# A change to a kernel

A Trainium2 kernel in raw Bass. Each change is traced through the code before it is run; then its result is given, and at the end why.

## The inputs

From the reference program:

~~~python
D_MODEL = 1024
BATCH = 1
SEQ = 2048
DEPTH = 1
CHUNK = 64
NORM_EPS = 1e-6
POOL_WIDTH = D_MODEL // 4
POOL_WINDOWS = (2, 4, 8, 16)
POOL_GROUPS = len(POOL_WINDOWS)
POOL_GROUP_DIM = POOL_WIDTH // POOL_GROUPS
ATTN_HEAD_DIM = 64
ATTN_HEADS = D_MODEL // 256
ATTN_V_DIM = 2 * ATTN_HEAD_DIM
ATTN_QK_WIDTH = ATTN_HEADS * 2 * ATTN_HEAD_DIM
ATTN_V_WIDTH = ATTN_HEADS * ATTN_V_DIM
ROPE_THETA = 10000.0
Q_BLOCK = 128
SSM_WIDTH = D_MODEL // 4
SSM_GROUP_DIM = 16
SSM_GROUPS = SSM_WIDTH // SSM_GROUP_DIM
SSM_STATE = 64
DT_MIN = 0.001
DT_MAX = 0.1
IN_WIDTH = POOL_WIDTH + 2 * ATTN_QK_WIDTH + ATTN_V_WIDTH + SSM_WIDTH
N_BRANCHES = 3
MOE_GROUPS = 4
EXPERTS_PER_GROUP = 8
N_EXPERTS = MOE_GROUPS * EXPERTS_PER_GROUP
TOP_K_EXPERT = 2
EXPERT_FF = 512
MOE_BLOCK = 128
kernel_name = "hybrid_chunk_causal_pool_diffattn_s5_hmoe"
~~~

The reference program's inputs, by name, type and shape:

~~~text
x: float32 [1, 2048, 1024]
c: float32 [1, 1024]
positions: int32 [1, 2048]
ada_w: float32 [1, 1024, 6144]
ada_b: float32 [1, 6144]
norm1_g: float32 [1, 1024]
w_in: float32 [1, 1024, 2048]
pool_w: float32 [1, 4, 64, 64]
pool_scale: float32 [1, 256]
q_norm_g: float32 [1, 64]
k_norm_g: float32 [1, 64]
lambda_q1: float32 [1, 64]
lambda_k1: float32 [1, 64]
lambda_q2: float32 [1, 64]
lambda_k2: float32 [1, 64]
subln_g: float32 [1, 128]
lam_re: float32 [1, 16, 64]
lam_im: float32 [1, 16, 64]
log_dt: float32 [1, 16]
b_re: float32 [1, 16, 64, 16]
b_im: float32 [1, 16, 64, 16]
c_re: float32 [1, 16, 16, 64]
c_im: float32 [1, 16, 16, 64]
d_skip: float32 [1, 256]
glu_w: float32 [1, 256, 256]
glu_b: float32 [1, 256]
proj_a: float32 [1, 256, 1024]
proj_b: float32 [1, 512, 1024]
proj_c: float32 [1, 256, 1024]
gate_w: float32 [1, 1024, 3072]
gate_b: float32 [1, 3072]
w_out: float32 [1, 1024, 1024]
norm2_g: float32 [1, 1024]
router_g_w: float32 [1, 1024, 4]
router_g_b: float32 [1, 4]
router_e_w: float32 [1, 1024, 32]
router_e_b: float32 [1, 32]
moe_w1: float32 [1, 32, 1024, 512]
moe_w3: float32 [1, 32, 1024, 512]
moe_w2: float32 [1, 32, 512, 1024]
~~~

## The kernel

This version passes the check below. Parts that the changes do not touch are left out, as marked.

~~~python
import math
from contextlib import ExitStack
import numpy as np
import concourse.bass as bass
from concourse import mybir
F32 = mybir.dt.float32
F32R = mybir.dt.float32r
I32 = mybir.dt.int32
U32 = mybir.dt.uint32
ALU = mybir.AluOpType
ACT = mybir.ActivationFunctionType
AX = mybir.AxisListType.X
P = 128
T = 2048
D = 1024
KD = D // P
NT = T // P
# ... lines 18 to 34 left out
NE = 32
FF = 512
# ... lines 37 to 73 left out
        self.eng, self.sem, self.n = eng, sem, 0
# ... lines 75 to 79 left out
class Stage:
# ... lines 81 to 86 left out
    def sb(self, name, shape, dt=F32):
        return self.ctx.enter_context(self.nc.sbuf_tensor(f"{self.name}_{name}", shape, dt))
    def ps(self, name, shape):
        return self.ctx.enter_context(self.nc.psum_tensor(f"{self.name}_{name}", shape, F32))
# ... lines 91 to 98 left out
    def end(self):
# ... lines 100 to 119 left out
def stage_front(nc, g, h_hi, h_lo):
    XR, AR, W = 8, 3, 2 * D
    x_t = g["x"][0].rearrange("(t p) n -> p t n", p=P)
    with Stage(nc, "front") as s:
# ... lines 124 to 139 left out
        x_ready = [s.sem(f"x_ready{i}") for i in range(XR)]
# ... lines 141 to 191 left out
            def _(pool):
                nc.gpsimd.memset(eps[:], EPS).then_inc(q["eps_made"], 1)
                for i in range(NT):
                    if not on_dve(i):
                        pool.wait_ge(q["reduced"], i + 1)
                        nc.gpsimd.tensor_scalar(x[:, i % XR, :], x[:, i % XR, :], ss[:, i:i + 1], None, ALU.mult).then_inc(q["scaled_pool"], 1)
# ... lines 198 to 272 left out
def gate_plan():
    wanted = [7] * 4 + [5] * 4 + [3] * 8
    first, last = KD, 2 * KD
# ... lines 276 to 291 left out
def stage_attention(nc, g, h_hi, h_lo, late_hi, late_lo, wt):
    RING = 3
# ... lines 294 to 301 left out
    pairs = [(i, c, min(512, (i + 1) * P - c * 512), c == i // 4) for i in range(NT) for c in range(i // 4 + 1)]
# ... lines 303 to 307 left out
    with Stage(nc, "att") as s:
# ... lines 309 to 312 left out
        S = s.sb("S", [P, RING, 2, T])
# ... lines 314 to 317 left out
        raw, w_hi, w_lo = wt["raw"], wt["w_hi"], wt["w_lo"]
# ... lines 319 to 336 left out
        with nc.Block() as block:
# ... lines 338 to 387 left out
            def _(pe):
# ... lines 389 to 422 left out
                def gate(gn):
                    gu, k = gn // KD, gn % KD
                    c, tb = gu // 2, gu % 2
                    b, at = c % 2, slice(tb * 512, (tb + 1) * 512)
                    if k == 0 and tb == 0 and c >= 1:
                        pe.wait_ge(q["w_split"], c)
                    if k == 0 and gu >= 1:
                        pe.wait_ge(q["gate_placed"], gu)
                    pe.matmul(bank[7][:], w_hi[b][:, k, :], h_hi[:, k, at], start=k == 0, stop=False)
                    pe.matmul(bank[7][:], w_hi[b][:, k, :], h_lo[:, k, at], start=False, stop=False)
                    mm = pe.matmul(bank[7][:], w_lo[b][:, k, :], h_hi[:, k, at], start=False, stop=k == KD - 1)
                    if k == KD - 1:
                        mm.then_inc(q["gate_summed"], 1)
# ... lines 436 to 587 left out
            def _(dve):
                link = Chain(dve, q["dve_done"])
                def evacuate(h, p):
# ... lines 591 to 596 left out
                    for m in range(2):
                        dve.wait_ge(q["scored"], 2 * (NP * h + p) + m + 1)
                        to, frm = S[:, at, m, c * 512:c * 512 + width], bank[p % 2 * 2 + m][:, :width]
# ... lines 600 to 648 left out
                for h in range(HEADS):
# ... lines 650 to 680 left out
                    for c in range(4):
                        at = slice(c * 512, (c + 1) * 512)
                        slot = (NT * h + NT - 1) % RING
# ... lines 684 to 690 left out
    return {"raw": wt["raw"], "w_hi": wt["w_hi"] + [sb("gw_hi2", [P, KD, P], F32R, ctx)],
            "w_lo": wt["w_lo"] + [sb("gw_lo2", [P, KD, P], F32R, ctx)],
            "out": sb("gate_out", [P, 2, 512], ctx=ctx),
            "gb": sb("gate_gb", [P, 3 * KD], ctx=ctx),
            "gbt": sb("gate_gbt", [P, 8], ctx=ctx)}
class GateFill:
    def __init__(self, nc, g, sems, tiles, h_hi, h_lo, c0, count, ring, last=False):
        self.nc, self.g, self.tiles, self.h_hi, self.h_lo = nc, g, tiles, h_hi, h_lo
        self.c0, self.count, self.ring, self.last = c0, count, ring, last
# ... lines 700 to 711 left out
        sp.dma_start(self.tiles["raw"][:], src[:, :, bass.ds((self.c0 + j) * P, P)]).then_inc(self.raw_ready, 16)
# ... lines 713 to 721 left out
        at = slice(T // 2 + u % 2 * 512, T // 2 + u % 2 * 512 + 512)
# ... lines 723 to 738 left out
        self.nc.scalar.copy(self.tiles["w_hi"][b][:].rearrange("p k n -> p (k n)"),
                            self.tiles["raw"][:].rearrange("p k n -> p (k n)")).then_inc(self.w_high, 1)
# ... lines 741 to 743 left out
        self.nc.gpsimd.tensor_tensor(self.tiles["w_lo"][b][:].rearrange("p k n -> p (k n)"), self.tiles["raw"][:].rearrange("p k n -> p (k n)"),
                                     self.tiles["w_hi"][b][:].rearrange("p k n -> p (k n)").bitcast(F32), ALU.subtract).then_inc(self.w_split, 1)
# ... lines 746 to 763 left out
        pe.matmul(self.bank[u % 2][:], self.tiles["w_hi"][b][:, k, :], high[:, k, :], start=k == 0, stop=False)
        pe.matmul(self.bank[u % 2][:], self.tiles["w_hi"][b][:, k, :], low[:, k, :], start=False, stop=False)
        mm = pe.matmul(self.bank[u % 2][:], self.tiles["w_lo"][b][:, k, :], high[:, k, :], start=False, stop=k == KD - 1)
        if k == KD - 1:
            mm.then_inc(self.summed, 1)
def stage_pool(nc, g, uc, tiles, h_hi, h_lo):
    with Stage(nc, "pooling") as s:
# ... lines 771 to 776 left out
        first = s.sb("first", [P, 2, 16])
# ... lines 778 to 813 left out
            def _(pool):
                nc.gpsimd.memset(pw[:], 0.0).then_inc(zeroed, 1)
                pool.wait_ge(small, 16 * 6)
                fill.take_bias(pool)
                for j in range(3):
                    fill.lower(pool, j)
# ... lines 820 to 836 left out
            def _(act):
                fill.higher(act, 0)
                act.wait_ge(small, 16 * 6)
                for n in range(8):
                    c, tb = n // TB, n % TB
                    if tb == 0:
                        for u in range(3 * c, 3 * c + 3):
                            fill.out(act, u)
                    act.wait_ge(mixed, n + 1)
                    at = slice(tb * 512, (tb + 1) * 512)
                    nc.scalar.activation(ya[:, c, at], bank[n % 2][:], ACT.Copy, scale=ps_col[:, c:c + 1]).then_inc(placed, 1)
                    act.wait_ge(placed, n + 1)
                    nc.scalar.copy(ya_hi[:, c, at], ya[:, c, at]).then_inc(y_high, 1)
# ... lines 850 to 879 left out
def stage_ssm(nc, g, uc, ycT, tiles, h_hi, h_lo):
    GU = 4
    LEVELS = (SC - 1).bit_length()
    with Stage(nc, "ssm") as s:
# ... lines 884 to 906 left out
        RJ, R, ucp, U = (ycT[:].rearrange("p a n -> p (a n)")[:, i * 1024:(i + 1) * 1024] for i in range(4))
        RJ = RJ.rearrange("p (a b n) -> p a b n", a=2, b=GU)
        R = R.rearrange("p (a b n) -> p a b n", a=2, b=GU)
        ucp = ucp.rearrange("p (a b n) -> p a b n", a=2, b=GU)
        U = U.rearrange("p (b n) -> p b n", b=GU)
# ... lines 912 to 943 left out
            def _(pool):
                fill_set.take_bias(pool)
                for j in range(4):
                    fill_set.lower(pool, j)
# ... lines 948 to 1061 left out
        with nc.Fori(0, GROUPS // GU) as turn:
            fill = GateFill(nc, g, fill_set, tiles, h_hi, h_lo, turn * 3 + 7, 3, 1)
            with nc.Block() as block:
                mine = bass.ds(turn * GU, GU)
                @block.sync
                def _(sp):
                    for u in range(6):
                        fill.store(sp, u)
                    fill.wait_all(sp)
                @block.gpsimd
                def _(pool):
                    fill.take_bias(pool)
                    for j in range(3):
                        fill.lower(pool, j)
# ... lines 1076 to 1136 left out
                def _(pe):
# ... lines 1138 to 1182 left out
                    for f in range(2):
                        for gi in range(GU):
                            to = bank[4 + f][:, gi * P:(gi + 1) * P]
# ... lines 1186 to 1219 left out
            def _(pool):
                fill_end.take_bias(pool)
                for j in range(4):
                    fill_end.lower(pool, j)
# ... lines 1224 to 1321 left out
    return {"raw": sb("w_raw", [P, KD, P]),
            "w_hi": [sb(f"w_hi{b}", [P, KD, P], F32R) for b in range(2)],
            "w_lo": [sb(f"w_lo{b}", [P, KD, P], F32R) for b in range(2)]}
def stage_project(nc, g, h_hi, h_lo, wt):
# ... lines 1326 to 1336 left out
    raw, w_hi, w_lo = wt["raw"], wt["w_hi"], wt["w_lo"]
# ... lines 1338 to 1340 left out
    with Stage(nc, "project") as s:
# ... lines 1342 to 1361 left out
        with nc.Block() as block:
# ... lines 1363 to 1425 left out
            def _(pool):
                nc.gpsimd.memset(eps[:], EPS).then_inc(q["biased"], 1)
                nc.gpsimd.memset(half_pi[:], math.pi / 2).then_inc(q["biased"], 1)
                pool.wait_ge(q["small"], 16 * 5)
                nc.gpsimd.tensor_scalar(gcol[:, 0:1], gcol[:, 0:1], DH ** -0.5, None, ALU.mult).then_inc(q["biased"], 1)
# ... lines 1431 to 1475 left out
            def _(act):
                def split(c):
                    act.wait_ge(q["raw_ready"], 16 * (c + 1))
                    if c >= 2:
                        act.wait_ge(q["summed"], TB * (c - 1))
                    nc.scalar.copy(w_hi[c % 2][:].rearrange("p k n -> p (k n)"), raw[:].rearrange("p k n -> p (k n)")).then_inc(q["w_high"], 1)
# ... lines 1482 to 1523 left out
            def _(dve):
                link = Chain(dve, q["dve_done"])
                def split(c):
                    dve.wait_ge(q["w_high"], c + 1)
                    nc.vector.tensor_tensor(w_lo[c % 2][:].rearrange("p k n -> p (k n)"), raw[:].rearrange("p k n -> p (k n)"),
                                            w_hi[c % 2][:].rearrange("p k n -> p (k n)").bitcast(F32), ALU.subtract).then_inc(q["w_split"], 1)
# ... lines 1530 to 1540 left out
                def finish_row(r):
                    to = acc[r % 2][0:1, :]
# ... lines 1543 to 1598 left out
def stage_merge_out(nc, g, lg):
    NU = KD * TB
    PIECES = 2 * KD
    RAW = 8
# ... lines 1603 to 1608 left out
    with Stage(nc, "out") as s:
        w_hi, w_lo = s.sb("w_hi", [P, KD, D], F32R), s.sb("w_lo", [P, KD, D], F32R)
        y_hi = [s.sb(f"y_hi{b}", [P, KD, 512], F32R) for b in range(2)]
        y_lo = [s.sb(f"y_lo{b}", [P, KD, 512], F32R) for b in range(2)]
        raw = s.sb("raw", [P, RAW, 512])
# ... lines 1614 to 1622 left out
        def load_piece(sp, n):
            nh, k = (n % PIECES) // KD, n % KD
# ... lines 1625 to 1633 left out
        def piece_high(act, n):
            nh, k = (n % PIECES) // KD, n % KD
            act.wait_ge(raw_ready[n % RAW], 16 * (n // RAW + 1))
            nc.scalar.copy(w_hi[:, k, at512(nh)], raw[:, n % RAW, :]).then_inc(q["w_high"], 1)
        def piece_low(dve, n):
            nh, k = (n % PIECES) // KD, n % KD
# ... lines 1640 to 1642 left out
        with ExitStack() as first:
            sg = first.enter_context(nc.sbuf_tensor("out_sg", [P, 3, 3, 512], F32))
            mx = first.enter_context(nc.sbuf_tensor("out_mx", [P, 2, 512], F32))
            mx_hi = first.enter_context(nc.sbuf_tensor("out_mx_hi", [P, 2, 512], F32R))
            mx_lo = first.enter_context(nc.sbuf_tensor("out_mx_lo", [P, 2, 512], F32R))
            with nc.Block() as block:
# ... lines 1649 to 1692 left out
                def _(pe):
                    for m in range(NU):
# ... lines 1695 to 1700 left out
                        for br, (k0, kn) in enumerate(ks):
                            to = bank[(m % 2) * 3 + br]
# ... lines 1703 to 1733 left out
                def _(dve):
# ... lines 1735 to 1740 left out
                    for m in range(NU):
                        gate = [sg[:, m % 3, br, :] for br in range(3)]
                        to, ps = mx[:, m % 2, :], [bank[(m % 2) * 3 + br][:] for br in range(3)]
# ... lines 1744 to 1764 left out
        RX = 3
# ... lines 1766 to 1768 left out
        h2 = s.sb("h2", [P, 2, D])
# ... lines 1770 to 1777 left out
        x_ready = [s.sem(f"x_ready{i}") for i in range(RX)]
        x1_stored = [s.sem(f"x1_stored{i}") for i in range(RX)]
        h2_stored = [s.sem("h2_stored0"), s.sem("h2_stored1")]
        with nc.Block() as block:
# ... lines 1782 to 1810 left out
            def _(pe):
                def product(i, nh):
# ... lines 1813 to 1818 left out
                    to = bank[(i % 2) * 2 + nh]
# ... lines 1820 to 1826 left out
                def turn(i):
                    pe.wait_ge(q["shifted"], i + 1)
                    for half in range(2):
                        if i >= 1:
                            pe.wait_ge(q["placed"], 2 * (i - 1) + half + 1)
# ... lines 1832 to 1865 left out
            def _(dve):
# ... lines 1867 to 1870 left out
                def add(i):
                    dve.wait_ge(x_ready[i % RX], 16 * (i // RX + 1))
                    for nh in range(2):
                        dve.wait_ge(q["summed"], 2 * i + nh + 1 if i >= 2 else (2 * nh + i + 1))
                        if i >= 1:
                            dve.wait_ge(q["x1_made"], i)
                        nc.vector.tensor_tensor(t[:, at512(nh)], bank[(i % 2) * 2 + nh][:], rows[:, 0, at512(nh)], ALU.mult).then_inc(q["added"], 1)
                    dve.wait_ge(q["added"], 2 * i + 2)
                    nc.vector.tensor_tensor(x[:, i % RX, :], x[:, i % RX, :], t[:], ALU.add).then_inc(q["x1_made"], 1)
                def scale(i):
# ... lines 1881 to 1885 left out
                    nc.vector.scalar_tensor_tensor(h2[:, i % 2, :], x[:, i % RX, :], ss[:, i:i + 1], rows[:, 2, :], ALU.mult, ALU.mult).then_inc(q["scaled"], 1)
# ... lines 1887 to 1891 left out
            def _(pool):
                nc.gpsimd.memset(wr[:], 0.0).then_inc(q["zeroed"], 1)
                pool.wait_ge(q["small"], 80)
                for i in range(NT):
                    pool.wait_ge(q["scaled"], i + 1)
                    nc.gpsimd.tensor_tensor(h2[:, i % 2, :], h2[:, i % 2, :], rows[:, 1, :], ALU.add).then_inc(q["shifted"], 1)
            @block.scalar
            def _(act):
# ... lines 1900 to 1904 left out
                for i in range(NT + 2):
                    if i < NT:
# ... lines 1907 to 1911 left out
                        nc.scalar.activation(ss[:, i:i + 1], ss[:, i:i + 1], ACT.Sqrt, scale=1.0 / D, bias=eps[:]).then_inc(q["rooted"], 1)
                    if 1 <= i <= NT:
                        j = i - 1
                        for half in range(2):
                            act.wait_ge(q["turned"], 2 * j + half + 1)
                            if j >= 2:
                                act.wait_ge(q["routed"], j - 1)
                            nc.scalar.copy(h2T[:, j % 2, half * 4:half * 4 + 4, :], bank[4 + half][:].rearrange("p (a n) -> p a n", n=P)).then_inc(q["placed"], 1)
# ... lines 1920 to 1922 left out
                        nc.scalar.copy(lt[:, j % 2, :], bank[6][0:36, (j % 2) * P:(j % 2 + 1) * P]).then_inc(q["moved"], 1)
                    if i >= 2:
                        j = i - 2
                        act.wait_ge(q["returned"], j + 1)
                        nc.scalar.copy(lg[:, j, :], bank[7][:, 0:36]).then_inc(q["logged"], 1)
        s.end()
def stage_route(nc, g, r, lg):
    NB = 72
    with Stage(nc, "route") as s:
# ... lines 1932 to 1937 left out
        idx = s.sb("idx", [P, NT, 8], U32)
# ... lines 1939 to 1948 left out
        at = s.sb("at", [P, 2, NT], I32)
# ... lines 1950 to 1954 left out
        blk = s.sb("blk", [1, 96])
# ... lines 1956 to 1959 left out
        with nc.Block() as block:
            @block.sync
            def _(sp):
                sp.dma_start(rb[:, 0:4], g["router_g_b"].broadcast_to([P, 4])).then_inc(q["small"], 16)
                sp.dma_start(rb[:, 4:36], g["router_e_b"].broadcast_to([P, 32])).then_inc(q["small"], 16)
            @block.scalar
            def _(act):
                act.wait_ge(q["shifted"], 1)
                nc.scalar.activation(eg[:], eg[:], ACT.Exp).then_inc(q["exped"], 1)
                act.wait_ge(q["diffed"], 1)
                nc.scalar.activation(sm[:], sm[:], ACT.Exp).then_inc(q["exped2"], 1)
            @block.tensor
            def _(pe):
                pe.wait_ge(q["counted"], 1)
                m = M[:].rearrange("p t e -> p (t e)")
                pe.matmul(pa[:], const(g, "before"), m, start=True, stop=True).then_inc(q["ranked"], 1)
                pe.matmul(pb[:], const(g, "ones"), m, start=True, stop=True).then_inc(q["ranked"], 1)
            @block.gpsimd
            def _(pool):
                nc.gpsimd.memset(zero[:], 0.0).then_inc(q["zeroed"], 1)
                pool.wait_ge(q["zeroed"], 1)
                pool.dma_start(g["slots"].rearrange("(p b) a -> p (b a)", p=P), zero[:]).then_inc(q["scattered"], 16)
                pool.wait_ge(q["scattered"], 16)
                pool.wait_ge(q["ready"], 1)
                for a in range(2):
                    for t in range(NT):
                        pool.indirect_dma_start(out=g["slots"], out_offset=bass.IndirectOffsetOnAxis(ap=scat[:, a, t:t + 1], axis=0),
                                                in_=tok[:, t:t + 1], in_offset=None).then_inc(q["scattered"], 16)
                pool.wait_ge(q["scattered"], 16 * (1 + 2 * NT))
                pool.dma_start(r["slot_tok"][:], g["slots"].rearrange("(p b) a -> p (b a)", p=P)).then_inc(q["scattered"], 16)
                pool.wait_ge(q["scattered"], 16 * (2 + 2 * NT))
            @block.vector
            def _(dve):
# ... lines 1993 to 2002 left out
                tt(eg[:], gl, over(gm[:], [P, NT, 4]), ALU.subtract).then_inc(q["shifted"], 1)
# ... lines 2004 to 2011 left out
                for t in range(NT):
                    link(nc.vector.max(top[:, t, :], em[:, t, :]))
                    link(nc.vector.max_index(idx[:, t, :], top[:, t, :], em[:, t, :]))
                dve.wait_ge(q["exped"], 1)
                link(nc.vector.tensor_reduce(gm[:], eg[:], AX, ALU.add))
                tt(sm[:], top[:, :, 1], top[:, :, 0], ALU.subtract).then_inc(q["diffed"], 1)
# ... lines 2018 to 2022 left out
                for a in range(2):
                    link(nc.vector.tensor_copy(ef[:, a, :], idx[:, :, a]))
                    link(tt(O[:, a], const(g, "iota").unsqueeze(1).broadcast_to([P, NT, NE]), over(ef[:, a, :], [P, NT, NE]), ALU.is_equal))
# ... lines 2026 to 2036 left out
                frm, to = e0, e1
                for lv in range(5):
                    by = 1 << lv
                    link(nc.vector.tensor_copy(to[:, :by], frm[:, :by]))
                    link(tt(to[:, by:], frm[:, by:], frm[:, :NE - by], ALU.add))
                    frm, to = to, frm
                ends, starts = frm, to
                link(tt(starts[:], ends[:], nb[:], ALU.subtract))
                link(ts(starts[:], starts[:], float(P), None, ALU.mult))
                link(tt(rank[:], pa[:].rearrange("p (t e) -> p t e", e=NE), pre[:, 0:NT, :], ALU.add))
                link(tt(rank[:], rank[:], starts[:].unsqueeze(1).broadcast_to([P, NT, NE]), ALU.add))
# ... lines 2048 to 2056 left out
                nc.vector.memset(nb[:], 0.0).then_inc(q["ready"], 1)
                link(tt(cmp[:], ends[0:1, :].unsqueeze(1).broadcast_to([1, 96, NE]),
                        const(g, "blk")[0:1, :].unsqueeze(2).broadcast_to([1, 96, NE]), ALU.is_le))
                link(nc.vector.tensor_reduce(blk[:], cmp[:], AX, ALU.add))
                link(ts(blk[:], blk[:], float(NE - 1), None, ALU.min))
                link(nc.vector.tensor_copy(r["blk"][0:1, 0:96], blk[:]))
                link(nc.vector.tensor_copy(r["blk"][0:1, 96:96 + NE], ends[0:1, :]))
                link(ts(r["blk"][0:1, 128:129], r["blk"][0:1, 96 + NE - 1:96 + NE], 1, None, ALU.arith_shift_right))
        s.end()
def stage_experts(nc, g, r):
    w1, w3 = (g[n][0].rearrange("e (k p) n -> e p k n", p=P) for n in ("moe_w1", "moe_w3"))
# ... lines 2068 to 2087 stand in the diff
        x_ready = [s.kept_sem("x_ready0"), s.kept_sem("x_ready1")]
# ... lines 2089 to 2094 stand in the diff
                def load(e, u, src, c0, k, sem):
                    sp.dma_start(W[:, u * SLOT + c0:u * SLOT + c0 + W13].rearrange("p (k n) -> p k n", k=k),
                                 src[bass.ds(e, 1)].rearrange("a p k n -> p (a k) n")).then_inc(sem[u], 16)
                def load_13(e, u):
                    load(e, u, w1, 0, KD, w13_ready)
                    load(e, u, w3, W13, KD, w13_ready)
                def load_2(e, u):
                    load(e, u, w2, 2 * W13, KF, w2_ready)
                for u in range(2):
                    load_13(u, u)
                    load_2(u, u)
                    sp.wait_ge(w13_ready[u], 32)
                    sp.sem_inc(q["w13_arrived"], 1)
                    sp.wait_ge(w2_ready[u], 16)
                    sp.sem_inc(q["w2_arrived"], 1)
# ... lines 2110 to 2142 stand in the diff
                def turn_x(b, n, par):
                    pe.wait_ge(x_ready[par], n * 16 + 16)
                    for half in range(2):
                        for j in range(4):
# ... lines 2147 to 2197 stand in the diff
                    act.wait_ge(q["y_placed"], b * 2 + 4)
                    act.dma_start(g["ybuf"][bass.ds(b * P, P), :], y[:, par, :]).then_inc(stored[par], 16)
                count = pairs(act)
# ... lines 2201 to 2241 stand in the diff
    x1_t = g["x1"].rearrange("(t p) n -> p t n", p=P)
    o_t = g["out"][0].rearrange("(t p) n -> p t n", p=P)
    with Stage(nc, "comb") as s:
        row = s.sb("row", [P, D])
        x = s.sb("x", [P, U, D])
        ya = [[s.sb(f"y{a}{i}", [P, D]) for i in range(U)] for a in range(2)]
        idx = s.sb("idx", [P, 2, U], U32)
        wt = s.sb("wt", [P, 2, U])
        small, copied, weighted, summed, scaled, done, stored = (s.sem(n) for n in "small copied weighted summed scaled done stored".split())
        x_ready = [s.sem(f"x_ready{i}") for i in range(U)]
        y_ready = [s.kept_sem(f"y_ready{i}") for i in range(U)]
        with nc.Block() as block:
            @block.sync
            def _(sp):
                sp.dma_start(row[:], g["rows"][3:4, :].broadcast_to([P, D])).then_inc(small, 16)
                sp.wait_ge(small, 16)
        s.end()
        with nc.Fori(0, NT // U) as turn:
            with nc.Block() as block:
                @block.sync
                def _(sp):
                    for i in range(U):
                        sp.dma_start(x[:, i, :], x1_t[:, bass.ds(turn * U + i, 1), :].rearrange("p a n -> p (a n)")).then_inc(x_ready[i], 16)
                    for i in range(U):
                        sp.wait_ge(done, i + 1)
                        sp.dma_start(o_t[:, bass.ds(turn * U + i, 1), :].rearrange("p a n -> p (a n)"), x[:, i, :]).then_inc(stored, 16)
                    sp.wait_ge(stored, 16 * U)
                @block.gpsimd
                def _(pool):
                    nc.gpsimd.tensor_copy(idx[:], r["dest"][:, :, bass.ds(turn * U, U)]).then_inc(copied, 1)
                    pool.wait_ge(copied, 1)
                    for i in range(U):
                        for a in range(2):
                            pool.indirect_dma_start(out=ya[a][i][:], out_offset=None, in_=g["ybuf"],
                                                    in_offset=bass.IndirectOffsetOnAxis(ap=idx[:, a, i:i + 1], axis=0)).then_inc(y_ready[i], 16)
                @block.scalar
                def _(act):
                    nc.scalar.copy(wt[:], r["wt"][:, :, bass.ds(turn * U, U)]).then_inc(weighted, 1)
                    act.wait_ge(weighted, 1)
                    for i in range(U):
                        act.wait_ge(y_ready[i], turn * 32 + 32)
                        nc.scalar.activation(ya[0][i][:], ya[0][i][:], ACT.Copy, scale=wt[:, 0, i:i + 1]).then_inc(scaled, 1)
                @block.vector
                def _(dve):
                    for i in range(U):
                        dve.wait_ge(scaled, i + 1)
                        dve.wait_ge(x_ready[i], 16)
                        a, b = ya[0][i][:], ya[1][i][:]
                        nc.vector.scalar_tensor_tensor(a, b, wt[:, 1, i:i + 1], a, ALU.mult, ALU.add).then_inc(summed, 1)
                        dve.wait_ge(summed, 3 * i + 1)
                        nc.vector.tensor_tensor(a, a, row[:], ALU.mult).then_inc(summed, 1)
                        dve.wait_ge(summed, 3 * i + 2)
                        nc.vector.tensor_tensor(x[:, i, :], x[:, i, :], a, ALU.add).then_inc(summed, 1)
                        dve.wait_ge(summed, 3 * i + 3)
                        dve.sem_inc(done, 1)
            s.end()
INPUTS = ("x c positions ada_w ada_b norm1_g w_in pool_w pool_scale q_norm_g k_norm_g lambda_q1 lambda_k1 lambda_q2 lambda_k2 "
          "subln_g lam_re lam_im log_dt b_re b_im c_re c_im d_skip glu_w glu_b proj_a proj_b proj_c gate_w gate_b w_out norm2_g "
          "router_g_w router_g_b router_e_w router_e_b moe_w1 moe_w3 moe_w2").split()
def program(nc, g):
    g["rows"] = nc.dram_tensor("rows", (4, D), F32, kind="Internal").ap()
# ... lines 2303 to 2310 left out
    for n in ("x1", "h2"):
        g[n] = nc.dram_tensor(n, (T, D), F32, kind="Internal").ap()
    g["slots"] = nc.dram_tensor("slots", (P * 72, 1), U32, kind="Internal").ap()
    g["ybuf"] = nc.dram_tensor("ybuf", (NB_OUT * P, D), F32, kind="Internal").ap()
    with ExitStack() as keep:
        def sb(name, shape, dt=F32, ctx=keep):
            return ctx.enter_context(nc.sbuf_tensor(name, shape, dt))
# ... lines 2318 to 2322 left out
        with ExitStack() as halves:
# ... lines 2324 to 2326 left out
            with nc.sbuf_tensor("h_lo1", [P, KD, T // 2], F32R) as h_lo1:
                stage_front(nc, g, h_hi, [h_lo, h_lo1])
                wt = weight_tiles(lambda name, shape, dt=F32: weight_room.enter_context(nc.sbuf_tensor(name, shape, dt, side="right")))
                stage_project(nc, g, h_hi, [h_lo, h_lo1], wt)
            stage_attention(nc, g, h_hi[0], h_lo, late_hi, late_lo, wt)
        with ExitStack() as mixers:
            h_hi = [late_hi, sb("late1_hi", [P, KD, 512], F32R, mixers)]
            h_lo = [late_lo, sb("late1_lo", [P, KD, 512], F32R, mixers)]
            uc = sb("uc", [P, 2, T], ctx=mixers)
            tiles = gate_tiles(sb, mixers, wt)
            stage_pool(nc, g, uc, tiles, h_hi, h_lo)
            ycT = sb("ycT", [P, 2, T], ctx=mixers)
            stage_ssm(nc, g, uc, ycT, tiles, h_hi, h_lo)
        weight_room.close()
# ... lines 2341 to 2351 stand in the diff
    import numpy as _np
    import concourse.bacc as _bacc
    from concourse.bass_utils import run_bass_kernel_spmd as _run
    nc = _bacc.Bacc("TRN2", target_bir_lowering=False, num_devices=1)
    arrays, g = {}, {}
    for name in INPUTS:
        a = _np.ascontiguousarray(inputs[name])
        arrays[f"in_{name}"] = a
        g[name] = nc.dram_tensor(f"in_{name}", a.shape, mybir.dt.from_np(a.dtype), kind="ExternalInput").ap()
    pack = constant_pack()
    arrays["const_pack"] = pack
    g["const_pack"] = nc.dram_tensor("const_pack", pack.shape, F32, kind="ExternalInput").ap()
    g["out"] = nc.dram_tensor("out", (1, T, D), F32, kind="ExternalOutput").ap()
# ... lines 2365 to 2367 left out
~~~

## The check

Each version is built for the chip and then run in the instruction-level simulator with its race detector on. The run must end, and the outputs must be finite and agree with the reference within bounds. A version can fail by a data race, a semaphore race, a deadlock, NaN or inf, wrong values, a read of memory that it has not written, or a refusal by the build. The simulator fills memory that was never written with NaN and refuses most reads of bytes that still belong to an earlier tile.

## Change 1, to the kernel above

~~~diff
--- before.py
+++ after.py
@@ -2068,20 +2068,25 @@
     w2 = g["moe_w2"][0].rearrange("e (k p) n -> e p k n", p=P)
     KF = FF // P
     W13, SLOT = KD * FF, 3 * KD * FF
+    R, PW, P13, P2 = 8, 1024, 8, 4
+    ON_POOL = (2, 6, 9, 11)
     h2 = g["h2"]
+    def slot(odd, p):
+        return (p if odd else p + 4) % R
     with Stage(nc, "moe") as s:
         W = s.sb("W", [P, 2 * SLOT])
+        w_hi, w_lo = s.sb("w_hi", [P, R, PW], F32R), s.sb("w_lo", [P, R, PW], F32R)
         x = [s.sb(f"x{i}", [P, D]) for i in range(2)]
         idx = [s.sb(f"idx{i}", [P, 1], U32) for i in range(2)]
-        xT = s.sb("xT", [P, 2, KD, P])
+        xT_hi, xT_lo = s.sb("xT_hi", [P, 2, KD, P], F32R), s.sb("xT_lo", [P, 2, KD, P], F32R)
         sg, hm = s.sb("sg", [P, FF]), s.sb("hm", [P, FF])
-        hT = s.sb("hT", [P, KF, P])
+        hT_hi, hT_lo = s.sb("hT_hi", [P, KF, P], F32R), s.sb("hT_lo", [P, KF, P], F32R)
         y = s.sb("y", [P, 2, D])
         xb = [s.ps(f"xb{i}", [P, 512]) for i in range(2)]
         h1b, h3b, htb = s.ps("h1b", [P, 512]), s.ps("h3b", [P, 512]), s.ps("htb", [P, 512])
         yb = [s.ps(f"yb{i}", [P, 512]) for i in range(2)]
-        names = ("w13_arrived w2_arrived block_done idx_copied x_turned x_placed h_summed gated silued hidden h_turned h_placed "
-                 "y_placed go gathering finished").split()
+        names = ("w13_arrived w2_arrived w13_high w2_high w13_low_dve w13_low_pool w2_low_dve w2_low_pool used idx_copied x_turned x_high x_split "
+                 "gated silued hidden h_turned h_high h_split y_placed go gathering finished").split()
         q = {n: s.sem(n) for n in names}
         w13_ready = [s.sem("w13_ready0"), s.sem("w13_ready1")]
         w2_ready = [s.sem("w2_ready0"), s.sem("w2_ready1")]
@@ -2089,6 +2094,10 @@
         stored = [s.sem("stored0"), s.sem("stored1")]
         def pairs(eng):
             return eng.value_load(r["blk"][0:1, 128:129], min_val=NE // 2, max_val=32)
+        def expert(eng, b):
+            return eng.value_load(r["blk"][0:1, bass.ds(b, 1)], min_val=0, max_val=NE - 1)
+        def raw(e, p):
+            return W[:, bass.ds((e % 2) * SLOT + p * PW, PW)]
         with nc.Block() as block:
             @block.sync
             def _(sp):
@@ -2110,33 +2119,20 @@
                 with sp.Fori(1, NE // 2) as i:
                     for u in range(2):
                         end = sp.value_load(r["blk"][0:1, bass.ds(i * 2 + (96 + u - 2), 1)], min_val=1, max_val=64)
-                        sp.wait_ge(q["h_summed"], end * 2)
+                        sp.wait_ge(q["w13_low_dve"], end * 6)
+                        sp.sem_inc(q["go"], 1)
+                        sp.wait_ge(q["w13_low_pool"], end * 2)
                         sp.sem_inc(q["go"], 1)
                         load_13(i * 2 + u, u)
-                        sp.wait_ge(q["block_done"], end)
+                        sp.wait_ge(q["w2_low_dve"], end * 2)
+                        sp.sem_inc(q["go"], 1)
+                        sp.wait_ge(q["w2_low_pool"], end * 2)
                         sp.sem_inc(q["go"], 1)
                         load_2(i * 2 + u, u)
                         sp.wait_ge(w13_ready[u], i * 32 + 32)
                         sp.sem_inc(q["w13_arrived"], 1)
                         sp.wait_ge(w2_ready[u], i * 16 + 16)
                         sp.sem_inc(q["w2_arrived"], 1)
-            @block.gpsimd
-            def _(pool):
-                def gather(b, n, par):
-                    pool.wait_ge(q["x_turned"], b + 1)
-                    nc.gpsimd.tensor_copy(idx[par][:], r["slot_tok"][:, bass.ds(b, 1)]).then_inc(q["idx_copied"], 1)
-                    pool.wait_ge(q["idx_copied"], b + 1)
-                    pool.sem_inc(q["gathering"], 1)
-                    pool.indirect_dma_start(out=x[par][:], out_offset=None, in_=h2,
-                                            in_offset=bass.IndirectOffsetOnAxis(ap=idx[par][:, 0:1], axis=0)).then_inc(x_ready[par], 16)
-                count = pairs(pool)
-                gather(0, 0, 0)
-                gather(1, 0, 1)
-                with pool.Fori(0, count) as i:
-                    for b, par in ((i * 2 + 2, 0), (i * 2 + 3, 1)):
-                        gather(b, i + 1, par)
-                pool.wait_ge(x_ready[1], count * 16 + 16)
-                pool.sem_inc(q["finished"], 1)
             @block.tensor
             def _(pe):
                 ident = const(g, "ident")
@@ -2147,51 +2143,86 @@
                             k = half * 4 + j
                             mm = pe.transpose(xb[half][:, j * P:(j + 1) * P], x[par][:, k * P:(k + 1) * P], ident)
                     mm.then_inc(q["x_turned"], 1)
-                def products_13(b, par, e):
-                    pe.wait_ge(q["x_placed"], b * 2 + 2)
-                    pe.wait_ge(q["w13_arrived"], e + 1)
-                    base = (e % 2) * SLOT
-                    for hb, c0 in ((h1b, 0), (h3b, W13)):
-                        for k in range(KD):
-                            mm = pe.matmul(hb[:], xT[:, par, k, :], W[:, bass.ds(base + (c0 + k * FF), FF)], start=k == 0, stop=k == KD - 1)
-                        mm.then_inc(q["h_summed"], 1)
+                def products_13(b, par):
+                    pe.wait_ge(q["x_split"], b * 2 + 2)
+                    for p in range(P13):
+                        if p in ON_POOL:
+                            pe.wait_ge(q["w13_low_pool"], b * 2 + (ON_POOL.index(p) + 1))
+                        else:
+                            pe.wait_ge(q["w13_low_dve"], b * 6 + (p + 1 - sum(a < p for a in ON_POOL)))
+                        at = slot(par, p) if par is not None else p
+                        for j in range(2):
+                            k, cols_ = p % 4 * 2 + j, slice(j * FF, (j + 1) * FF)
+                            to, first, last = h1b if p < 4 else h3b, k == 0, k == KD - 1
+                            n = par or 0
+                            pe.matmul(to[:], xT_hi[:, n, k, :], w_hi[:, at, cols_], start=first, stop=False)
+                            pe.matmul(to[:], xT_hi[:, n, k, :], w_lo[:, at, cols_], start=False, stop=False)
+                            mm = pe.matmul(to[:], xT_lo[:, n, k, :], w_hi[:, at, cols_], start=False, stop=last)
+                        mm.then_inc(q["used"], 1)
                 def turn_h(b):
                     pe.wait_ge(q["hidden"], b + 1)
                     for k in range(KF):
                         mm = pe.transpose(htb[:, k * P:(k + 1) * P], hm[:, k * P:(k + 1) * P], ident)
                     mm.then_inc(q["h_turned"], 1)
-                def product_2(b, e):
-                    pe.wait_ge(q["h_placed"], b + 1)
+                def product_2(b, odd):
+                    pe.wait_ge(q["h_split"], b + 1)
                     pe.wait_ge(q["y_placed"], b * 2 + 2)
-                    pe.wait_ge(q["w2_arrived"], e + 1)
-                    base = (e % 2) * SLOT + 2 * W13
-                    for nh in range(2):
-                        for k in range(KF):
-                            mm = pe.matmul(yb[nh][:], hT[:, k, :], W[:, bass.ds(base + (k * D + nh * 512), 512)], start=k == 0, stop=k == KF - 1)
-                    mm.then_inc(q["block_done"], 1)
-                def expert(b):
-                    return pe.value_load(r["blk"][0:1, bass.ds(b, 1)], min_val=0, max_val=NE - 1)
+                    for k in range(KF):
+                        p = P13 + k
+                        if p in ON_POOL:
+                            pe.wait_ge(q["w2_low_pool"], b * 2 + (ON_POOL.index(p) - 1))
+                        else:
+                            pe.wait_ge(q["w2_low_dve"], b * 2 + (k // 2 + 1))
+                        at = slot(odd, p)
+                        for nh in range(2):
+                            cols_ = slice(nh * 512, nh * 512 + 512)
+                            pe.matmul(yb[nh][:], hT_hi[:, k, :], w_hi[:, at, cols_], start=k == 0, stop=False)
+                            pe.matmul(yb[nh][:], hT_hi[:, k, :], w_lo[:, at, cols_], start=False, stop=False)
+                            mm = pe.matmul(yb[nh][:], hT_lo[:, k, :], w_hi[:, at, cols_], start=False, stop=k == KF - 1)
+                        mm.then_inc(q["used"], 1)
                 count = pairs(pe)
                 pe.sem_inc(q["x_turned"], 2)
                 turn_x(0, 0, 0)
-                products_13(0, 0, expert(0))
+                products_13(0, None)
                 turn_x(1, 0, 1)
                 turn_h(0)
                 with pe.Fori(0, count) as i:
                     for b, par in ((i * 2 + 1, 1), (i * 2 + 2, 0)):
-                        products_13(b, par, expert(b))
+                        products_13(b, par)
                         turn_x(b + 1, i + 1, 1 - par)
-                        product_2(b - 1, expert(b - 1))
+                        product_2(b - 1, par)
                         turn_h(b)
-                product_2(count * 2, expert(count * 2))
+                product_2(count * 2, 1)
             @block.scalar
             def _(act):
+                def high_13(b, par, e, ps, first=False):
+                    act.wait_ge(q["w13_arrived"], e + 1)
+                    for p in ps:
+                        if not first:
+                            act.wait_ge(q["used"], b * 12 + (p + 1 - 12))
+                        at = p if first else slot(par, p)
+                        nc.scalar.copy(w_hi[:, at, :], raw(e, p)).then_inc(q["w13_high"], 1)
+                def high_2(b, odd, e):
+                    act.wait_ge(q["w2_arrived"], e + 1)
+                    for k in range(KF):
+                        act.wait_ge(q["used"], b * 12 + (k + 9))
+                        nc.scalar.copy(w_hi[:, slot(odd, P13 + k), :], raw(e, P13 + k)).then_inc(q["w2_high"], 1)
                 def place_x(b, par):
                     act.wait_ge(q["x_turned"], b + 3)
                     for half in range(2):
-                        nc.scalar.copy(xT[:, par, half * 4:half * 4 + 4, :], xb[half][:].rearrange("p (a n) -> p a n", n=P)).then_inc(q["x_placed"], 1)
+                        nc.scalar.copy(xT_hi[:, par, half * 4:half * 4 + 4, :], xb[half][:].rearrange("p (a n) -> p a n", n=P)).then_inc(q["x_high"], 1)
+                def gate(b, first=False):
+                    if first:
+                        act.wait_ge(q["used"], 4)
+                    else:
+                        act.wait_ge(q["used"], b * 12)
+                        act.wait_ge(q["hidden"], b)
+                    nc.scalar.activation(sg[:], h1b[:], ACT.Sigmoid).then_inc(q["gated"], 1)
+                def place_h(b):
+                    act.wait_ge(q["h_turned"], b + 1)
+                    nc.scalar.copy(hT_hi[:].rearrange("p k n -> p (k n)"), htb[:]).then_inc(q["h_high"], 1)
                 def place_y(b, n, par):
-                    act.wait_ge(q["block_done"], b + 1)
+                    act.wait_ge(q["used"], b * 12 + 20)
                     act.wait_ge(stored[par], n * 16 + 16)
                     for nh in range(2):
                         nc.scalar.copy(y[:, par, nh * 512:(nh + 1) * 512], yb[nh][:]).then_inc(q["y_placed"], 1)
@@ -2201,41 +2232,126 @@
                 act.sem_inc(q["y_placed"], 2)
                 for par in range(2):
                     act.sem_inc(stored[par], 16)
+                high_13(0, 0, expert(act, 0), range(4), first=True)
                 place_x(0, 0)
-                act.wait_ge(q["h_summed"], 1)
-                nc.scalar.activation(sg[:], h1b[:], ACT.Sigmoid).then_inc(q["gated"], 1)
+                high_13(0, 0, expert(act, 0), range(4, 8), first=True)
+                e = expert(act, 1)
+                high_13(1, 1, e, range(0, 4))
+                gate(0, True)
+                high_13(1, 1, e, range(4, 8))
                 place_x(1, 1)
+                place_h(0)
                 with act.Fori(0, count) as i:
                     for b, par in ((i * 2 + 1, 1), (i * 2 + 2, 0)):
-                        act.wait_ge(q["h_summed"], b * 2 + 1)
-                        act.wait_ge(q["hidden"], b)
-                        nc.scalar.activation(sg[:], h1b[:], ACT.Sigmoid).then_inc(q["gated"], 1)
+                        high_2(b - 1, par, expert(act, b - 1))
+                        gate(b)
+                        e = expert(act, b + 1)
+                        high_13(b + 1, 1 - par, e, range(0, 4))
                         place_x(b + 1, 1 - par)
+                        high_13(b + 1, 1 - par, e, range(4, 8))
                         place_y(b - 1, i, 1 - par)
+                        place_h(b)
+                act.wait_ge(q["w13_low_dve"], count * 12 + 12)
+                act.wait_ge(q["w13_low_pool"], count * 4 + 4)
+                e = expert(act, count * 2)
+                for k in range(KF):
+                    nc.scalar.copy(w_hi[:, slot(1, P13 + k), :], raw(e, P13 + k)).then_inc(q["w2_high"], 1)
                 place_y(count * 2, count, 0)
                 act.wait_ge(stored[0], count * 16 + 32)
                 act.wait_ge(stored[1], count * 16 + 16)
                 act.sem_inc(q["finished"], 1)
             @block.vector
             def _(dve):
-                def hidden(b, first=False):
+                def low_13(b, par, e, ps, first=False):
+                    for p in ps:
+                        if p not in ON_POOL:
+                            dve.wait_ge(q["w13_high"], b * 8 + (p + 1))
+                            at = p if first else slot(par, p)
+                            nc.vector.tensor_tensor(w_lo[:, at, :], raw(e, p), w_hi[:, at, :].bitcast(F32), ALU.subtract).then_inc(q["w13_low_dve"], 1)
+                def low_2(b, odd, e):
+                    for k in (0, 2):
+                        at = slot(odd, P13 + k)
+                        dve.wait_ge(q["w2_high"], b * 4 + (k + 1))
+                        nc.vector.tensor_tensor(w_lo[:, at, :], raw(e, P13 + k), w_hi[:, at, :].bitcast(F32), ALU.subtract).then_inc(q["w2_low_dve"], 1)
+                def split_x(b, par):
+                    for half in range(2):
+                        dve.wait_ge(q["x_high"], b * 2 + (half + 1))
+                        at = xT_hi[:, par, half * 4:half * 4 + 4, :]
+                        nc.vector.tensor_tensor(xT_lo[:, par, half * 4:half * 4 + 4, :], xb[half][:].rearrange("p (a n) -> p a n", n=P),
+                                                at.bitcast(F32), ALU.subtract).then_inc(q["x_split"], 1)
+                def silu(b, first=False):
                     dve.wait_ge(q["gated"], b + 1)
                     if not first:
                         dve.wait_ge(q["h_turned"], b)
                     nc.vector.tensor_tensor(hm[:], sg[:], h1b[:], ALU.mult).then_inc(q["silued"], 1)
+                def hidden(b, first=False):
                     dve.wait_ge(q["silued"], b + 1)
-                    dve.wait_ge(q["h_summed"], b * 2 + 2)
+                    dve.wait_ge(q["used"], 8 if first else b * 12 + 4)
                     nc.vector.tensor_tensor(hm[:], hm[:], h3b[:], ALU.mult).then_inc(q["hidden"], 1)
-                def place_h(b):
-                    dve.wait_ge(q["h_turned"], b + 1)
-                    nc.vector.tensor_copy(hT[:].rearrange("p k n -> p (k n)"), htb[:]).then_inc(q["h_placed"], 1)
+                def split_h(b):
+                    dve.wait_ge(q["h_high"], b + 1)
+                    nc.vector.tensor_tensor(hT_lo[:].rearrange("p k n -> p (k n)"), htb[:], hT_hi[:].rearrange("p k n -> p (k n)").bitcast(F32),
+                                            ALU.subtract).then_inc(q["h_split"], 1)
                 count = pairs(dve)
+                e = expert(dve, 0)
+                low_13(0, 0, e, range(4), first=True)
+                split_x(0, 0)
+                low_13(0, 0, e, range(4, 8), first=True)
+                e = expert(dve, 1)
+                low_13(1, 1, e, range(0, 4))
+                silu(0, True)
+                low_13(1, 1, e, range(4, 7))
                 hidden(0, True)
-                place_h(0)
+                low_13(1, 1, e, range(7, 8))
+                split_x(1, 1)
+                split_h(0)
                 with dve.Fori(0, count) as i:
-                    for b in (i * 2 + 1, i * 2 + 2):
+                    for b, par in ((i * 2 + 1, 1), (i * 2 + 2, 0)):
+                        low_2(b - 1, par, expert(dve, b - 1))
+                        silu(b)
+                        e = expert(dve, b + 1)
+                        low_13(b + 1, 1 - par, e, range(0, 3))
                         hidden(b)
-                        place_h(b)
+                        low_13(b + 1, 1 - par, e, range(3, 4))
+                        split_x(b + 1, 1 - par)
+                        low_13(b + 1, 1 - par, e, range(4, 8))
+                        split_h(b)
+                dve.wait_ge(q["w13_low_pool"], count * 4 + 4)
+                low_2(count * 2, 1, expert(dve, count * 2))
+            @block.gpsimd
+            def _(pool):
+                def gather(b, n, par):
+                    pool.wait_ge(q["x_turned"], b + 1)
+                    nc.gpsimd.tensor_copy(idx[par][:], r["slot_tok"][:, bass.ds(b, 1)]).then_inc(q["idx_copied"], 1)
+                    pool.wait_ge(q["idx_copied"], b + 1)
+                    pool.sem_inc(q["gathering"], 1)
+                    pool.indirect_dma_start(out=x[par][:], out_offset=None, in_=h2,
+                                            in_offset=bass.IndirectOffsetOnAxis(ap=idx[par][:, 0:1], axis=0)).then_inc(x_ready[par], 16)
+                def low_13(b, par, e, first=False):
+                    for p in ON_POOL[:2]:
+                        at = p if first else slot(par, p)
+                        pool.wait_ge(q["w13_high"], b * 8 + (p + 1))
+                        nc.gpsimd.tensor_tensor(w_lo[:, at, :], raw(e, p), w_hi[:, at, :].bitcast(F32), ALU.subtract).then_inc(q["w13_low_pool"], 1)
+                def low_2(b, odd, e):
+                    for p in ON_POOL[2:]:
+                        at = slot(odd, p)
+                        pool.wait_ge(q["w2_high"], b * 4 + (p + 1 - P13))
+                        nc.gpsimd.tensor_tensor(w_lo[:, at, :], raw(e, p), w_hi[:, at, :].bitcast(F32), ALU.subtract).then_inc(q["w2_low_pool"], 1)
+                count = pairs(pool)
+                gather(0, 0, 0)
+                gather(1, 0, 1)
+                low_13(0, 0, expert(pool, 0), first=True)
+                gather(2, 1, 0)
+                low_13(1, 1, expert(pool, 1))
+                with pool.Fori(0, count) as i:
+                    for b, par in ((i * 2 + 1, 1), (i * 2 + 2, 0)):
+                        gather(b + 2, i + 1, par)
+                        low_2(b - 1, par, expert(pool, b - 1))
+                        low_13(b + 1, 1 - par, expert(pool, b + 1))
+                pool.wait_ge(q["w13_low_dve"], count * 12 + 12)
+                low_2(count * 2, 1, expert(pool, count * 2))
+                pool.wait_ge(x_ready[0], count * 16 + 32)
+                pool.sem_inc(q["finished"], 1)
         s.end()
 def stage_combine(nc, g, r):
     U = 8
@@ -2341,11 +2457,11 @@
         shared_room.close()
         moe_part(nc, g, sb)
 def moe_part(nc, g, sb):
-    lg = sb("lg", [P, NT, 36])
     r = {"wt": sb("wt", [P, 2, NT]), "dest": sb("dest", [P, 2, NT], U32),
          "slot_tok": sb("slot_tok", [P, 72], U32), "blk": sb("blk", [1, 136], I32)}
-    stage_merge_out(nc, g, lg)
-    stage_route(nc, g, r, lg)
+    with nc.sbuf_tensor("lg", [P, NT, 36], F32) as lg:
+        stage_merge_out(nc, g, lg)
+        stage_route(nc, g, r, lg)
     stage_experts(nc, g, r)
     stage_combine(nc, g, r)
 def kernel(**inputs):
~~~

### Trace

1. The diff, hunk by hunk.
   - Setup: ring constants `R=8`, `PW=1024`, `P13=8`, `P2=4`, `ON_POOL`, and `slot()`. New F32R tiles `w_hi`, `w_lo`, `xT_hi/lo`, `hT_hi/lo`, and new semaphores, `used` among them.
   - `expert()` and `raw()` helpers.
   - sync: waits on `w13_low_*` and `w2_low_*` replace `h_summed` and `block_done`. The old gpsimd block is removed.
   - tensor: three-pass products from the ring, each piece incrementing `used`.
   - scalar: `high_13`, `high_2`, `gate`, `place_h`, a changed wait in `place_y`, and a new tail.
   - vector and gpsimd: low parts, splits, and gathers one block earlier.
   - `moe_part`: `lg` is scoped to merge and route.

2. Piece geometry. W13 = 8*512 = 4096 elements, which is 4 pieces of 1024. Pieces 0..3 are w1, 4..7 are w3, 8..11 are w2, and SLOT = 12288 = 12 pieces. `raw(e, p)` lands on these. In w13, piece p holds k = p%4*2+j, matching `k, cols_`. In w2 a piece is one k of width D = 1024. The layout agrees.

3. Ring order on PE. 13(0) takes slots 0..7. 13(1) takes 0..7. w2(0), called with par 1, takes 0..3. 13(2) takes 4..7,0..3. w2(1) takes 4..7. 13(3) takes 0..7. As a running index these are 0-7, 8-15, 16-19, 20-27, 28-31, 32-39, each slot being index mod 8. Reader and writer pass the same parity.

4. `used` values. `mm.then_inc(q["used"], 1)` fires once per piece: 8 after 13(0), 16 after 13(1), 20 after w2(0), 28 after 13(2), 32 after w2(1). So 13(b) ends at 12b+4 and w2(b-1), inside the loop, ends at 12b+8.

5. Is a ring slot overwritten too early? Piece p of 13(b) has index 12b-4+p and needs `used` >= 12b+p-11. The code waits `b * 12 + (p + 1 - 12)`, the same value. w2(b) has index 12b+16+k and needs 12b+9+k, which `b * 12 + (k + 9)` gives. The low parts follow `w13_high` or `w2_high`, so `w_lo` is covered through the same wait.

6. Gate and hidden. h1b of block b is complete at 12b (four pieces), as `gate` waits. h3b is complete at 12b+4, as `hidden` waits. For block 0 the values are 4 and 8. h1b and h3b are rewritten by 13(b+1) only after `turn_h(b)`, which waits `hidden` b+1. Those banks are ordered.

7. Do scalar and vector meet in xb or htb? `split_x` waits `x_high` for its half, so vector reads xb[0] while scalar may read xb[1], a different bank. `split_h` waits `h_high`. PE rewrites xb only after `x_split` 2b+2 and htb only after `h_split`. No collision.

8. Weight reloads. For expert e = 2i+u, `end` is ends[e-2]. The six vector and two pool pieces per block give end*6 and end*2; w2 gives 2 and 2. The scalar reads precede the low reads. Could `w13_arrived` starve `high_13(b+1)`? With one block per expert, SP first needs `w2_low` through block b-1, and every engine runs its w2 part for b-1 before w13 for b+1. That line closes the cycle.

9. Gathers. `gather(b+2)` waits `x_turned` b+3, meaning turn_x(b) has finished, in the previous iteration. Par 0 gathers number count+2, so the final wait `count * 16 + 32` is met.

10. Is the unused 13(2*count+1) drained? Its last wait is 12(2count+1)-4 = 24count+8, which the PE loop does reach. The tail then waits `w13_low_dve` 12count+12 and `w13_low_pool` 4count+4, the totals of 2count+2 blocks. The four w2 pieces overwrite slots 0..3 after those waits. For `w_lo`, vector writes slots 0 and 2 after waiting on pool, and pool writes 1 and 3 after waiting on vector. Ordered.

11. The final `place_y`. PE's complete sequence adds 8 for `products_13(0, None)`, then 8+4 for each of the 2*count loop bodies, then 4 for `product_2(count * 2, 1)`. The total is 8 + 24count + 4 = 24count+12. Scalar's tail calls `place_y(count * 2, count, 0)`, whose first line is `act.wait_ge(q["used"], b * 12 + 20)`, so it needs 24count+20. With count = 16 the wait is 404 and the final value is 396.

12. Is that reading an off-by-formula? Inside the loop w2(b-1) ends at 12b+8 = 12(b-1)+20, because 13(b) ran before it. For b = 2count no 13(2count+1) runs on PE, so eight increments are missing. Could another line supply them? In the diff `used` is incremented only in `products_13` and `product_2`. PE's tail is followed directly by `@block.scalar`, and no `sem_inc` names `used`. The gap holds for every count.

13. Does PE at least reach that point? The final `product_2` needs `w2_low_dve` 4count+2, `w2_low_pool` 4count+2, `h_split` 2count+1 and `y_placed` 4count+2. `place_y(2count-1)` supplies the last as 2+4count, and the tails of scalar, vector and pool supply the rest. PE finishes, and scalar waits for ever.

14. Space. W 98304, rings 65536, x 8192, xT pair 16384, sg and hm 4096, hT pair 4096, y 8192: 204800 bytes. The `r` tiles add 128+128+288+544 = 1088. Against about 212,800 that leaves about 6,900 for the index tiles and constants. The size of the constant tile is left out, so the total cannot be formed; moving `lg` out frees 2304. F32R tiles written by scalar copies and by vector or pool subtracts already occur in the code.

15. Weighing. Ring reuse, PSUM sharing, reloads and gathers close. The last `place_y` waits for a count eight above the most PE produces, on every schedule. The expected result is a hang in the experts stage, with a small residue for an unseen space refusal.

Verdict before the run: it deadlocks (chance of passing: 3 in 100).

### Result

The version deadlocked.

~~~text
DeadlockException: Deadlock detected!
simulate(): machine quiescent with 5 timeline(s) still parked — deadlock:
  The program has branches, so an instruction said to be still to come may never run.
  Core 0: ACT is stuck at I-20679 (FusedRegOps, just before kernel.py:2228): moe_used (Sem179) is 588 and must be >= 596. Everything found on this core that adds to it has run; PE I-18686 (Matmult, kernel.py:2181) is the last in program order.
  Core 0: PL is stuck at I-20183 (EventSemaphore): barrier_Pool_Activation_PE_DVE_SP_gather (Sem96) is 3 and must be >= 4. ACT I-20174 (Drain) would add 1, but comes 9 instructions after I-20679, where ACT is stuck; 20 more instructions would add to it.
  Core 0: DVE is stuck at I-20179 (EventSemaphore, just after kernel.py:2275): barrier_Pool_Activation_PE_DVE_SP_release (Sem97) is 0 and must be >= 1. PL I-20184 (EventSemaphore) would add 4, but comes 1 instruction after I-20183, where PL is stuck; 5 more instructions would add to it.
  Core 0: PE is stuck at I-20177 (EventSemaphore, just after kernel.py:2181): barrier_Pool_Activation_PE_DVE_SP_release (Sem97) is 0 and must be >= 1. PL I-20184 (EventSemaphore) would add 4, but comes 1 instruction after I-20183, where PL is stuck; 5 more instructions would add to it.
  Core 0: SP is stuck at I-20181 (EventSemaphore, just before kernel.py:101): barrier_Pool_Activation_PE_DVE_SP_release (Sem97) is 0 and must be >= 1. PL I-20184 (EventSemaphore) would add 4, but comes 1 instruction after I-20183, where PL is stuck; 5 more instructions would add to it.
~~~

## Trying a fix

Steps 11 and 12 found it: with count 24, ACT's last `place_y` wants `moe_used` at 24*24+20 = 596, and PE ends at 588. The tail needs offset 12, the loop 20. The scalar tail also omits `high_2`'s `w2_arrived` wait, so it is added.

~~~diff
--- before.py
+++ after.py
@@ -2222,6 +2222,6 @@
                     act.wait_ge(q["h_turned"], b + 1)
                     nc.scalar.copy(hT_hi[:].rearrange("p k n -> p (k n)"), htb[:]).then_inc(q["h_high"], 1)
-                def place_y(b, n, par):
-                    act.wait_ge(q["used"], b * 12 + 20)
+                def place_y(b, n, par, ahead=20):
+                    act.wait_ge(q["used"], b * 12 + ahead)
                     act.wait_ge(stored[par], n * 16 + 16)
                     for nh in range(2):
@@ -2255,7 +2255,8 @@
                 act.wait_ge(q["w13_low_pool"], count * 4 + 4)
                 e = expert(act, count * 2)
+                act.wait_ge(q["w2_arrived"], e + 1)
                 for k in range(KF):
                     nc.scalar.copy(w_hi[:, slot(1, P13 + k), :], raw(e, P13 + k)).then_inc(q["w2_high"], 1)
-                place_y(count * 2, count, 0)
+                place_y(count * 2, count, 0, 12)
                 act.wait_ge(stored[0], count * 16 + 32)
                 act.wait_ge(stored[1], count * 16 + 16)
~~~

The last wait becomes 24count+12, exactly PE's total, and counts the final `product_2`; loop waits keep 20. The added `w2_arrived` wait is at most 32, which SP reaches with one increment per expert. It cannot close a cycle, since the blocks that gate the last load have had their low parts made before the tail. No tile grows. The remaining risk is a race or wrong values that the hang hid, here or in the combine stage. Chance of passing: 87 in 100.

The patched version passed the check.

The run confirms that offset 12 ends the hang and that the loop calls can keep 20; the patched version was not run on a chip. The patch cures the fault and gives up no overlap of the loop. The added `w2_arrived` wait was not tested alone, so the pass does not prove it. By the code it matters when the last block is the first of its expert; otherwise an earlier `high_2` has already waited for that count.

## Why change 1 failed

The rule comes from the code and the message: a wait above the largest value its increments can reach never ends. A chip would hang too (not run). The hang page of the Trainium skill lists unsatisfiable semaphore waits among the usual causes.

The old kernel was protected by `block_done`, which `product_2` alone incremented, so `b + 1` also fitted the last block.

The trace in hindsight. The forecast of a deadlock was right, by the true cause. Steps 11 and 12 decided it. The trace's sample count of 16 was illustrative; the run had a count of 24. Step 13, that PE finishes while scalar waits, is confirmed by PE parked at the barrier. One detail of step 13 is wrong: `h_split` 2count+1 comes from vector's last loop turn, `split_h(2count)`, not from a tail. Step 14's open doubt about space was settled when the build accepted change 1 and the simulator ran it. In the simulator, the patched version bears out the ring, PSUM and gather orders of steps 5 to 10. Step 15 says too widely that the reloads close: no step asked whether the scalar tail waits for the w2 load that it reads, and in change 1 it does not.

To carry over. When one semaphore comes to count two kinds of work in a software pipeline, recompute each wait for every peeled call, before the loop or after it: a formula fitted to the loop body can include increments from work that the peeled part never issues, as here from the next block's.
